# A change to a kernel

A Trainium2 kernel in raw Bass for eight cores. Each change is traced through the code before it is run; then its result is given, and at the end why.

## The inputs

From the reference program:

~~~python
D_MODEL = 1024
BATCH = 32
SEQ = 2048
DEPTH = 1
DEC_BATCH = 32
DEC_SEQ = 16
PAST_LEN = 2048
CHUNK = 64
LRU_WIDTH = D_MODEL // 2
ATTN_WIDTH = D_MODEL - LRU_WIDTH
HEAD_DIM = 64
N_HEADS = ATTN_WIDTH // HEAD_DIM
N_LRU_BLOCKS = 8
LRU_BLOCK = LRU_WIDTH // N_LRU_BLOCKS
CONV_WIDTH = 4
LRU_C = 8.0
LEFT_CHUNKS = 8
BAND = (LEFT_CHUNKS + 1) * CHUNK
MAX_REL = 128
D_FF = ((8 * D_MODEL // 3 + 255) // 256) * 256
IN_COLS = 2 * LRU_WIDTH + 3 * ATTN_WIDTH
EPS = 1e-6
CACHE_ROWS = min(LEFT_CHUNKS * CHUNK, PAST_LEN)
def setup_inputs(seed: int = 0) -> dict:
    key = jax.random.key(seed)
    ks = jax.random.split(key, 24)
    f32 = jnp.float32
    def nrm(k, shape, s):
        return s * jax.random.normal(k, shape, f32)
    u = jax.random.uniform(ks[14], (DEPTH, LRU_WIDTH), f32, 0.9, 0.999)
    s = u ** (1.0 / LRU_C)
    lam = jnp.log(s) - jnp.log1p(-s)
    return {
        'x_prompt': nrm(ks[0], (BATCH, SEQ, D_MODEL), 1.0),
        'x_sample': nrm(ks[1], (DEC_BATCH, DEC_SEQ, D_MODEL), 1.0),
        'state_conv': nrm(ks[2], (DEPTH, DEC_BATCH, CONV_WIDTH - 1, LRU_WIDTH), 1.0),
        'state_lru': nrm(ks[3], (DEPTH, DEC_BATCH, LRU_WIDTH), 0.5),
        'cache_k': nrm(ks[4], (DEPTH, DEC_BATCH, CACHE_ROWS, N_HEADS, HEAD_DIM), 1.0),
        'cache_v': nrm(ks[5], (DEPTH, DEC_BATCH, CACHE_ROWS, N_HEADS, HEAD_DIM), 1.0),
        'norm_mix': 1.0 + nrm(ks[6], (DEPTH, D_MODEL), 0.05),
        'w_in': nrm(ks[7], (DEPTH, D_MODEL, IN_COLS), D_MODEL ** -0.5),
        'conv_w': nrm(ks[8], (DEPTH, CONV_WIDTH, LRU_WIDTH), CONV_WIDTH ** -0.5),
        'conv_b': nrm(ks[9], (DEPTH, LRU_WIDTH), 0.02),
        'lru_wa': nrm(ks[10], (DEPTH, N_LRU_BLOCKS, LRU_BLOCK, LRU_BLOCK), LRU_BLOCK ** -0.5),
        'lru_ba': nrm(ks[11], (DEPTH, LRU_WIDTH), 0.02),
        'lru_wx': nrm(ks[12], (DEPTH, N_LRU_BLOCKS, LRU_BLOCK, LRU_BLOCK), LRU_BLOCK ** -0.5),
        'lru_bx': nrm(ks[13], (DEPTH, LRU_WIDTH), 0.02),
        'lru_lambda': lam,
        'rel_bias': nrm(ks[15], (DEPTH, N_HEADS, 2 * MAX_REL + 1), 0.1),
        'norm_lru_out': 1.0 + nrm(ks[16], (DEPTH, LRU_WIDTH), 0.05),
        'norm_attn_out': 1.0 + nrm(ks[17], (DEPTH, ATTN_WIDTH), 0.05),
        'w_out': nrm(ks[18], (DEPTH, D_MODEL, D_MODEL), D_MODEL ** -0.5),
        'norm_ffn': 1.0 + nrm(ks[19], (DEPTH, D_MODEL), 0.05),
        'w_gate': nrm(ks[20], (DEPTH, D_MODEL, D_FF), D_MODEL ** -0.5),
        'w_up': nrm(ks[21], (DEPTH, D_MODEL, D_FF), D_MODEL ** -0.5),
        'w_down': nrm(ks[22], (DEPTH, D_FF, D_MODEL), D_FF ** -0.5),
        'norm_final': 1.0 + nrm(ks[23], (D_MODEL,), 0.05),
    }
~~~

## The kernel

This version passes the check below. Parts that the changes do not touch are left out, as marked.

~~~python
import numpy as np
from contextlib import ExitStack
import concourse.bass as bass
import concourse.mybir as mybir
from concourse.bass_utils import run_bass_kernel_spmd
F32 = mybir.dt.float32
BF16 = mybir.dt.bfloat16
AF = mybir.ActivationFunctionType
ALU = mybir.AluOpType
D = 1024
LW = 512
DFF = 2816
NF = 22
INC = 2560
EPS = 1e-6
NEG = -30000.0
NCD = dict(allow_slow_non_contiguous=True)
C0 = 0.7978845608028654
C1 = 0.7978845608028654 * 0.044715
B_IN = [0, 1, 2, 3]
B_INV = 4
B_INK = 5
B_OUT = [6, 7]
B_GU = list(range(8, 19))
B_DN = list(range(19, 25))
NBLK = 25
NFW = 5
NMW = 5
NSLOTS = 66
NCAST = 14
SS1, R1, SS2, R2, SS3, R3, SSA, SL0, RL, SCA = (0, 4, 8, 12, 16, 20, 24, 28, 32, 36)
T1C, T2C, T3C, TAC, TLC, RS, SQL = (40, 44, 48, 52, 56, 60, 68)
IN_ORDER = {"p": [0, 1, 4, 5, 2, 3, 6, 7, 8, 9, 10, 11, 12, 13, 14, 15],
            "s": [8, 9, 10, 11, 12, 13, 14, 15, 0, 1, 4, 5, 2, 3, 6, 7]}
def tiles_of(NSEQ, SEQ, NS, DSEQ):
    NT = SEQ // 512
    tiles = []
    for s in range(NSEQ):
        for t in range(NT):
            tiles.append(dict(kind="p", s=s, t=t, nb=4, nr=128, ntok=512, nseg=1, L=512, last=(t == NT - 1),
                              row0=s * SEQ + t * 512, woff=(t % 2) * 512, vblk=[(4 * t + b) % 8 for b in range(4)]))
    tiles.append(dict(kind="s", s=0, t=0, nb=1, nr=NS * DSEQ, ntok=NS * DSEQ, nseg=NS, L=DSEQ, last=True, row0=0,
                      woff=512, vblk=[4]))
    return tiles
def casts_of(late_k):
    gu = [(g, i) for i in range(NF // 2) for g in "gu"]
    order = [("in", i) for i in (0, 2, 1, 3, 4, 5, 6, 7)] + [("v", 0), ("v", 1)] + [("out", i) for i in range(4)]
    ks, dn = [("k", 0), ("k", 1)], [("dn", half, i) for half in range(2) for i in range(6)]
    return order + (gu + dn + ks if late_k else gu[:16] + ks + gu[16:] + dn)
def cast_slots(n):
    at = [(0, -1)] * NCAST + [(0, s) for s in range(15, NSLOTS, 3)]
    return at + [(1, 2 * i) for i in range(n - len(at))]
def units_of(T, NS):
# ... lines 54 to 59 left out
    else:
        for sq in range(NS):
            for hg in range(2):
                out += [(sq, hg, cb, sq == 0 and cb == 0, False) for cb in range(4)]
        out += [(NS, hg, 4, False, True) for hg in range(2)]
    return out
def rounds_of(T, NS):
    us = units_of(T, NS)
    if T["kind"] == "s":
        return [[i, i + 1] for i in range(0, len(us), 2)] + [[]]
    out = []
    for i, (m, hg, kb, fst, lst) in enumerate(us):
        if fst or len(out[-1]) == 3:
            out.append([])
        out[-1].append(i)
    return out + [[]]
def plan_of(T, NS):
    plan = [[] for _ in range(NSLOTS)]
    def put(s, *step):
        plan[s].append(step)
# ... lines 80 to 131 left out
    if prompt:
        for i in range(len(rounds_of(T, NS))):
            first = [step for step in plan[34 + i] if step[0] in ("v", "o")]
            plan[34 + i] = first + [("att", i)] + [step for step in plan[34 + i] if step[0] not in ("v", "o")]
    return plan
def build(NSEQ, SEQ, NS, DSEQ=16):
    nc = bass.Bass("TRN2", target_bir_lowering=False)
    dt = lambda n, s, k="ExternalInput", d=F32: nc.dram_tensor(n, s, d, kind=k).ap()
    xp = dt("x_prompt", [NSEQ * SEQ, D])
    xs = dt("x_sample", [NS * DSEQ, D])
    state_conv = dt("state_conv", [NS, 3, LW])
# ... lines 143 to 163 left out
    O = "ExternalOutput"
# ... lines 165 to 176 left out
    tiles = tiles_of(NSEQ, SEQ, NS, DSEQ)
    J = len(tiles)
    BLK, UN, GRP, KV, LAST = [0], [0], [0], [0], [0]
# ... lines 180 to 185 left out
    GW = [8 * sum(T["last"] * T["nseg"] for T in tiles[:j]) for j in range(J + 1)]
# ... lines 187 to 190 left out
    def chunk(j, s):
        return ("gu"[s % 2], s // 2) if s < 2 * NF else ("d", (s - 2 * NF) // 11, (s - 2 * NF) % 11)
    fturn, mturn, mpos, xturn, fn, mn, mlast = {}, {}, {}, {}, [0] * 4, [0] * 3, 0
    f_loads, m_loads, now = [], [], 0
    def take_f(key, bank):
        fturn[key] = (bank, fn[bank])
        fn[bank] += 1
    def take_m(key, nbank):
        nonlocal mlast
        mlast = (mlast + 1) % nbank
        mturn[key] = (mlast, mn[mlast])
        mpos[key] = now
        mn[mlast] += 1
    xload_at = {}
    for p in range(J + 2):
        for s in range(NSLOTS):
            now += 1
            if p >= 2 and s < tiles[p - 2]["nb"]:
                xturn["n3", p - 2, s] = len(xturn)
            if p < J and 5 <= s < 5 + tiles[p]["nb"]:
                xload_at[p, s - 5] = now
            if 1 <= p <= J:
                j, ck = p - 1, chunk(p - 1, s)
# ... lines 214 to 219 left out
                        for b in range(tiles[j]["nb"]):
# ... lines 221 to 225 left out
            for step in mix(p, s):
# ... lines 227 to 235 left out
                        take_m(("s", p, i), nbank)
                if kind in ("sq1", "sq2"):
                    xturn["t" + kind[2], p, a[0]] = len(xturn)
                if kind == "ckx":
                    xturn["ck", p, a[0], a[1]] = len(xturn)
                if kind == "in" and a[0] % 2 == 0:
                    m_loads.append([(p, "in", a[0] // 2), ("in", p, a[0] + 1)])
                if kind in ("v", "k") and a[0] == 0:
                    for half in range(2):
                        m_loads.append([(p, kind, half), (kind, p, tiles[p]["nb"] - 1)])
                if kind == "o" and a == (0, 0):
                    for half in range(4):
                        m_loads.append([(p, "out", half), ("o", p, tiles[p]["nb"] - 1, 1)])
    xorder = list(xturn)
    casts = casts_of(SEQ >= 1536)
    cast_no = {key: i for i, key in enumerate(casts)}
    cast_at = cast_slots(len(casts))
    castpos = lambda key: NSLOTS * cast_at[cast_no[key]][0] + cast_at[cast_no[key]][1] + 9
    fslot = {l[0]: i for i, l in enumerate(f_loads)}
    mslot = {l[0]: i for i, l in enumerate(m_loads)}
    order = [(max(f_loads[i - NFW][2] if i >= NFW else 0, castpos(f_loads[i][0][1:]) if f_loads[i][0][0] == 0 else 0), 1,
              i, ("f", i)) for i in range(len(f_loads))]
    order += [(mpos[m_loads[i - NMW][1]] if i >= NMW else 0, 0, i, ("m", i)) for i in range(len(m_loads))]
    slot0 = xload_at[J - 1, 0] - 5
    order += [(slot0 + 5, -2, 0, ("state",))]
    for sq in range(NS):
        for half in range(2):
            order += [(slot0 + (28 + 7 * (sq - 1) + half if sq else 10), 2, half, ("ck", sq, half)),
                      (slot0 + (31 + 7 * (sq - 1) + half if sq else 10), 3, half, ("cv", sq, half))]
    order = [o[3] for o in sorted(order, key=lambda o: o[:3])]
    with ExitStack() as es:
        sb = lambda n, s, d=F32: es.enter_context(nc.sbuf_tensor(n, s, d))
        sem = lambda n: es.enter_context(nc.semaphore(n))
        fw = sb("fw", [128, NFW, 2048], BF16)
        mw = sb("mw", [128, NMW, 2048], BF16)
        X = sb("X", [128, 2, 4, D])
        actT = sb("actT", [128, 8, 512], BF16)
        ffnT = sb("ffnT", [128, 8, 512], BF16)
        hT = sb("hT", [128, NF, 512], BF16)
        tmp = sb("tmp", [128, 2, 4, 512])
        upre = sb("upre", [128, 4, 515])
        gbuf = sb("gbuf", [128, 4, 512])
        qT = sb("qT", [128, 8, 512], BF16)
        kT = sb("kT", [128, 4, 1024], BF16)
        vext = sb("vext", [128, 8, 8, 66], BF16)
        ucb = sb("ucb", [128, 2, 512], BF16)
        y2 = sb("y2", [128, 2, 512], BF16)
# ... lines 283 to 290 left out
        gfin = sb("gfin", [128, D])
        gw = sb("gw", [128, 2, 4, 128], BF16)
        ident = sb("ident", [128, 128], BF16)
        turned = sb("turned", [128, 128], BF16)
        ones = sb("ones", [128, 2], BF16)
        cst = sb("cst", [128, 64])
        st = sb("st", [128, 96])
        hprev = sb("hprev", [128, 4, 4])
        tails = sb("tails", [128, 2, 32])
        rowsT = sb("rowsT", [128, 2, 32])
        gains = sb("gains", [128, 3, 8])
        pp = lambda n: es.enter_context(nc.psum_tensor(n, [128, 512], F32))
        psF = [pp("psF%d" % i) for i in range(4)]
        psM = [pp("psM%d" % i) for i in range(3)]
        psO = pp("psO")
        CW = lambda j, c: cst[:, j * 4 + c: j * 4 + c + 1]
        CB = lambda c: cst[:, 16 + c: 17 + c]
        HBA = lambda c: cst[:, 20 + c: 21 + c]
        HBX = lambda c: cst[:, 24 + c: 25 + c]
        C8 = lambda c: cst[:, 28 + c: 29 + c]
        HC8 = lambda c: cst[:, 32 + c: 33 + c]
        EM05 = cst[:, 40:41]
        EP05 = cst[:, 41:42]
        s_x0, s_x = [sem("x0%d" % b) for b in range(4)], [sem("x%d" % b) for b in range(4)]
        s_ext, s_bias, s_gfin, g_mask, d_ident = sem("ext"), sem("bias"), sem("gfin"), sem("g_mask"), sem("d_ident")
        s_cast = [sem("cast%d" % i) for i in range(NCAST)]
        w_in_r = w_in.rearrange("(k p) c -> p k c", p=128)
        w_out_r = w_out.rearrange("(k p) c -> p k c", p=128)
        w_gu_r = {"g": w_gate.rearrange("(k p) c -> p k c", p=128), "u": w_up.rearrange("(k p) c -> p k c", p=128)}
        w_d_r = w_down.rearrange("(k p) c -> p k c", p=128)
        def scratch(key):
            kind, *i = key
            if kind == "dn":
                w = 2048 if i[1] < 5 else 1024
                return wsc[B_DN[i[1]]][:, i[0] * w:(i[0] + 1) * w]
            blk = {"in": B_IN[i[0] // 2 % 4], "v": B_INV, "k": B_INK, "out": B_OUT[i[0] // 2 % 2], "g": B_GU[i[0] % 11],
                   "u": B_GU[i[0] % 11]}[kind]
            h = {"g": 0, "u": 1}.get(kind, i[0] % 2)
            return wsc[blk][:, h * 2048:(h + 1) * 2048]
        def original(key):
            kind, *i = key
            if kind == "dn":
                return w_d_r[:, 4 * i[1]:min(4 * i[1] + 4, NF), i[0] * 512:(i[0] + 1) * 512]
            if kind in "gu":
                return w_gu_r[kind][:, :, i[0] * 256:(i[0] + 1) * 256]
            if kind == "in":
                return w_in_r[:, :, i[0] * 256:(i[0] + 1) * 256]
            if kind == "out":
                return w_out_r[:, 2 * i[0]:2 * i[0] + 2, :]
            c0 = 2048 if kind == "v" else 1536
            return w_in_r[:, 4 * i[0]:4 * i[0] + 4, c0:c0 + 512]
        def cast(g, n):
            if n >= NCAST:
                g.wait_ge(s_cast[n % NCAST], 16 * (n // NCAST))
            w = original(casts[n])
            g.dma_start(out=scratch(casts[n]).rearrange("p (k c) -> p k c", k=w.shape[1]), in_=w).then_inc(s_cast[n % NCAST], 16)
# ... lines 347 to 349 left out
        E8 = scr[0:8, 1, :]
        u_rows, u_misc, u_e8, u_cols, u_cst, u_gains = (sem("u_" + n) for n in ("rows", "misc", "e8", "cols", "cst", "gains"))
        u_clr, u_gst, u_id, u_half, u_lam, u_ext = (sem("u_" + n) for n in ("clr", "gst", "id", "half", "lam", "ext"))
        vectors = [(conv_w.rearrange("j (c p) -> (j c) p", p=128), 0)]
        vectors += [(w.rearrange("(c p) -> c p", p=128), r) for w, r in
                    [(conv_b, 16), (lru_ba, 20), (lru_bx, 24), (lru_lambda, 28),
                     (norm_mix, 32), (norm_ffn, 40), (norm_lru_out, 48), (norm_attn_out, 52)]]
        def setup_sync(sp):
            for w, r in vectors[5:]:
                if r == 32:
                    sp.wait_ge(u_clr, 1)
                sp.dma_start(out=rows[r:r + w.shape[0], :], in_=w).then_inc(u_rows, 16)
            for b in range(4):
                sp.dma_start(out=X[:, 0, b, :], in_=xp[b * 128:(b + 1) * 128, :]).then_inc(s_x0[b], 16)
            sp.wait_ge(u_ext, 2)
            sp.dma_start(out=ext, in_=E8[:, 0:400]).then_inc(s_ext, 16)
        def setup_gpsimd(g):
            for n in range(4):
# ... lines 368 to 428 left out
        block = es.enter_context(nc.Block())
        s_f = [sem("f%d" % i) for i in range(NFW)]
        s_m = [sem("m%d" % i) for i in range(NMW)]
        s_y = [sem("y%d" % b) for b in range(4)]
        s_k, s_v, s_state, s_tail = sem("k"), sem("v"), sem("state"), sem("tail")
        s_ck, s_cv = [sem("ck%d" % h) for h in range(2)], [sem("cv%d" % h) for h in range(2)]
        f_filled = [sem("f_filled%d" % i) for i in range(4)]
        f_taken = [sem("f_taken%d" % i) for i in range(4)]
        m_filled = [sem("m_filled%d" % i) for i in range(3)]
        m_taken = [sem("m_taken%d" % i) for i in range(3)]
        p_pv, p_dn = sem("p_pv"), sem("p_dn")
        a_sq1, a_ucb, a_gsq, a_e1, a_e2, a_tg, a_sqrt, a_sqA, a_sq2, a_tanh, a_sq3, a_cv = (
            sem("a_" + n) for n in ("sq1", "ucb", "gsq", "e1", "e2", "tg", "sqrt", "sqA", "sq2", "tanh", "sq3", "cv"))
        d_xs1, d_cv, d_iu, d_gl, d_b, d_scan, d_yl, d_rc, d_fin, d_ssl, d_yab, d_xs2, d_y, d_ck, d_tail, d_st = (
            sem("d_" + n) for n in ("xs1", "conv", "iu", "gl", "b", "scan", "yl", "rc", "fin", "ssl", "yab", "xs2", "y", "ck", "tail", "st"))
        g_t1, g_r1, g_hist, g_g1, g_g2, g_hp, g_y2, g_rl, g_sql, g_ta, g_sa, g_sca, g_t2, g_r2, g_t3, g_r3, g_z, g_w, g_si, g_yl = (
            sem("g_" + n) for n in ("t1", "r1", "hist", "g1", "g2", "hp", "y2", "rl", "sql", "ta", "sa", "sca", "t2",
                                    "r2", "t3", "r3", "z", "w", "si", "yl"))
        uv = lambda T, c: upre[:, c, 0:T["nseg"] * (3 + T["L"])].rearrange("p (s l) -> p s l", s=T["nseg"])
# ... lines 448 to 451 left out
        V = lambda T, c, k: tmp[:, c % 2, k - 1, 0:T["ntok"]]
        yv = lambda c: gbuf[:, c, :].bitcast(BF16)[:, 0:512]
        def kvst(T, which, b):
            if which == "k":
                return ya[0:T["nr"], b, :]
            return upre[0:T["nr"], b, 3:515] if T["kind"] == "p" else ya[0:T["nr"], 3, :]
# ... lines 458 to 460 left out
        CV = lambda sg: 12 * (sg % 2)
        HV = lambda sg: 24 + 4 * (sg % 2)
        def tail_views(conv, lru, nseg):
            out = []
            for kb in range((nseg + 1) // 2):
                n = min(2, nseg - 2 * kb)
                cr = conv[2 * kb:2 * kb + n].rearrange("s j (c p) -> (s j c) p", p=128)
                hr = lru[2 * kb:2 * kb + n].rearrange("s (c p) -> (s c) p", p=128)
                for g in range(4):
                    out.append((cr[:, 32 * g:32 * g + 32], rowsT[32 * g:32 * g + 12 * n, kb, :]))
                    out.append((hr[:, 32 * g:32 * g + 32], rowsT[32 * g + 24:32 * g + 24 + 4 * n, kb, :]))
            return out
        def wait_filled(e, key):
            e.wait_ge(m_filled[mturn[key][0]], mturn[key][1] + 1)
        def wait_taken(e, key):
            e.wait_ge(m_taken[mturn[key][0]], mturn[key][1] + 1)
        def wait_ffilled(e, key):
            e.wait_ge(f_filled[fturn[key][0]], fturn[key][1] + 1)
        def wait_ftaken(e, key):
            e.wait_ge(f_taken[fturn[key][0]], fturn[key][1] + 1)
        def wait_xsb(e, key):
            i = xturn[key] - 2
            if i >= 0:
                old = xorder[i]
                if old[0] == "n3":
                    e.wait_ge(a_sq3, BLK[old[1]] + old[2] + 1)
                else:
                    wait_filled(e, old)
        @block.tensor
        def _(pe):
            pe.wait_ge(d_ident, 1)
            def free(key):
                if mturn[key][1]:
                    pe.wait_ge(m_taken[mturn[key][0]], mturn[key][1])
                return mturn[key][0]
            def f_free(key):
                if fturn[key][1]:
                    pe.wait_ge(f_taken[fturn[key][0]], fturn[key][1])
                return fturn[key][0]
            def f_loaded(*blk):
                pe.wait_ge(s_f[fslot[blk] % NFW], 16 * (fslot[blk] // NFW + 1))
            def m_loaded(*blk):
                pe.wait_ge(s_m[mslot[blk] % NMW], 16 * (mslot[blk] // NMW + 1))
            def transposes(key, signal, at, nr):
                pe.wait_ge(signal, at)
                t = free(key)
                q = xturn[key] % 2
                for k in range(8):
                    i = pe.transpose(out=bf8(t)[:, k, 0:nr], in_=xsb[0:nr, q, k * 128:(k + 1) * 128],
                                     identity=ident[0:nr, 0:nr])
                i.then_inc(m_filled[t], 1)
            def feed_forward(j, s):
                T = tiles[j]
# ... lines 514 to 527 left out
                else:
# ... lines 529 to 535 left out
                    for b in range(nb):
# ... lines 537 to 542 left out
                        if c == 10:
                            i.then_inc(f_filled[t], 1)
                        elif b == nb - 1 and c % 2:
                            i.then_inc(p_dn, 1)
            def project(p, T, m):
                TS = slice(0, T["ntok"])
                if m == (8 if T["kind"] == "s" else 0):
                    for b in range(T["nb"]):
                        wait_taken(pe, ("t1", p, b))
                if m % 2 == 0:
                    m_loaded(p, "in", m // 2)
                wv = mw[:, mslot[p, "in", m // 2] % NMW, :].rearrange("p (k a c) -> p a k c", k=8, a=2)
                t = free(("in", p, m))
                for k in range(8):
                    i = pe.matmul(psM[t][:, TS], lhsT=wv[:, m % 2, k, :], rhs=actT[:, k, TS], start=(k == 0), stop=(k == 7))
                i.then_inc(m_filled[t], 1)
            def rows(p, T, which, b):
                nr = T["nr"]
                if b == 0:
                    m_loaded(p, which, 0)
                    m_loaded(p, which, 1)
                t = free((which, p, b))
                for k in range(8):
                    wv = mw[:, mslot[p, which, k // 4] % NMW, :].rearrange("p (k c) -> p k c", k=4)
                    i = pe.matmul(psM[t][0:nr, :], lhsT=actT[:, k, b * 128:b * 128 + nr], rhs=wv[:, k % 4, :],
                                  start=(k == 0), stop=(k == 7))
                i.then_inc(m_filled[t], 1)
            def gates(p, T, c):
                TS = slice(0, T["ntok"])
                pe.wait_ge(a_ucb, 4 * p + c + 1)
                for i in range(2):
                    t = free(("ga", p, c, i))
                    pe.matmul(psM[t][:, TS], lhsT=gw[:, i, c, :], rhs=ucb[:, c % 2, TS], start=True,
                              stop=True).then_inc(m_filled[t], 1)
            def squares(p, T, pr):
                nr = T["nr"]
                pe.wait_ge(g_y2, 4 * p + 2 * pr + 2)
                t = free(("ssl", p, pr))
                for b in range(T["nb"]):
                    for q in range(2):
                        i = pe.matmul(psM[t][0:nr, b:b + 1], lhsT=y2[:, q, b * 128:b * 128 + nr], rhs=ones[:, 0:1],
                                      start=(q == 0), stop=(q == 1), skip_group_check=True)
                i.then_inc(m_filled[t], 1)
            def scores(p, T, u):
# ... lines 587 to 599 left out
                for pair in range(2):
                    hp = hg * 2 + pair
                    i = pe.matmul(sv[0:nk, 2 * pair:2 * pair + 2, 0:ncol], lhsT=kT[:, hp, kcol:kcol + nk],
                                  rhs=qT[:, 2 * hp:2 * hp + 2, qs], start=(pair == 0), stop=(bias is None and pair == 1),
                                  skip_group_check=True)
                if bias is not None:
# ... lines 606 to 608 left out
            def values(p, T, u):
# ... lines 610 to 625 left out
                ov = o[:, 0:260].rearrange("p (h d) -> p h d", h=4)
                pu = pT0[:] if T["kind"] == "p" and kb == 0 else pT[:, (UN[p] + u) % 4, :]
                for jj in range(4):
                    i = pe.matmul(ov[0:w, jj, :], lhsT=pu[0:nk, jj * w:(jj + 1) * w],
                                  rhs=vext[0:nk, vb, hg * 4 + jj, 0:65], start=(fst and jj == 0), stop=(lst and jj == 3),
                                  skip_group_check=True)
                i.then_inc(p_pv, 1)
            def attention(p, T, i):
# ... lines 634 to 641 left out
                for u in rounds[p][i]:
                    if T["kind"] == "s" and u % 8 == 0 and u < 8 * NS:
                        for half in range(2):
                            wait_taken(pe, ("ck", p, u // 8, half))
                    scores(p, T, u)
            def y_transposes(p, T, b):
                nr = T["nr"]
                pe.wait_ge(d_yab, BLK[p] + b + 1)
                t = free(("tA", p, b))
                for hp in range(4):
                    i = pe.transpose(out=bf8(t)[:, hp, 0:nr], in_=yab[0:nr, b % 2, hp * 128:(hp + 1) * 128],
                                     identity=ident[0:nr, 0:nr])
                i.then_inc(m_filled[t], 1)
            def out(p, T, b, half):
                nr = T["nr"]
                if b == 0 and half == 0:
                    pe.wait_ge(g_yl, 4 * p + 4)
                    for i in range(4):
# ... lines 660 to 670 left out
            for p in range(J + 1):
                for s in range(NSLOTS):
                    if p:
                        feed_forward(p - 1, s)
                    for kind, *a in mix(p, s):
                        T = tiles[p]
# ... lines 677 to 694 left out
                        elif kind == "t2":
                            transposes(("t2", p, a[0]), d_xs2, BLK[p] + a[0] + 1, T["nr"])
        @block.scalar
        def _(a):
            setup_scalar(a)
            def feed_forward(j, s):
                ck, TS = chunk(j, s), slice(0, tiles[j]["ntok"])
                if ck[0] == "g":
                    f = ck[1]
                    wait_ffilled(a, ("g", j, f))
                    if NF * j + f >= 2:
                        wait_ftaken(a, ("u", j, f - 2) if f >= 2 else ("u", j - 1, NF + f - 2))
                    a.activation(out=scr[:, f % 2, TS], in_=psF[fbank(("g", j, f))][:, TS], func=AF.Tanh,
                                 scale=0.5).then_inc(a_tanh, 1)
            def square3(j, b):
                nr, q = tiles[j]["nr"], xturn["n3", j, b] % 2
                for half in range(2):
                    wait_ftaken(a, ("d", j, half, b))
                wait_xsb(a, ("n3", j, b))
                a.activation(out=xsb[0:nr, q, :], in_=X[0:nr, j % 2, b, :], func=AF.Square,
                             accum_out=st[0:nr, SS3 + b:SS3 + b + 1]).then_inc(a_sq3, 1)
            def square1(p, T, b):
                nr, q = T["nr"], xturn["t1", p, b] % 2
                if p:
                    a.wait_ge(s_x[b], 16 * p)
                else:
                    a.wait_ge(s_x0[b], 16)
                wait_xsb(a, ("t1", p, b))
                a.activation(out=xsb[0:nr, q, :], in_=X[0:nr, p % 2, b, :], func=AF.Square,
                             accum_out=st[0:nr, SS1 + b:SS1 + b + 1]).then_inc(a_sq1, 1)
            def project(p, T, m):
                TS, c, t = slice(0, T["ntok"]), m % 4, bank(("in", p, m))
                wait_filled(a, ("in", p, m))
                if m < 4:
                    if p:
                        a.wait_ge(g_hist, 4 * (p - 1) + c + 1)
                    if LAST[p]:
                        a.wait_ge(s_v, 16 * KV[p])
                    a.activation(out=uv(T, c)[:, :, 3:3 + T["L"]], in_=seg(T, psM[t][:, TS]),
                                 func=AF.Copy).then_inc(m_taken[t], 1)
                elif m < 8:
                    if p:
                        wait_filled(a, ("o", p - 1, tiles[p - 1]["nb"] - 1, 1))
                    a.activation(out=gbuf[:, c, TS], in_=psM[t][:, TS], func=AF.Copy).then_inc(m_taken[t], 1)
                elif m < 12:
                    a.activation(out=qT[0:64, 2 * c, TS], in_=psM[t][0:64, TS], func=AF.Copy)
                    a.activation(out=qT[64:128, 2 * c + 1, TS], in_=psM[t][64:128, TS],
                                 func=AF.Copy).then_inc(m_taken[t], 1)
                else:
                    a.activation(out=kT[:, c, T["woff"]:T["woff"] + T["ntok"]], in_=psM[t][:, TS],
# ... lines 745 to 759 left out
            def conv_copy(p, T, c):
                TS = slice(0, T["ntok"])
                a.wait_ge(d_cv, 16 * p + 4 * c + 4)
                if c >= 2:
                    wait_filled(a, ("ga", p, c - 2, 1))
                a.activation(out=ucb[:, c % 2, TS], in_=V(T, c, 4), func=AF.Copy).then_inc(a_ucb, 1)
            def gelu_square(p, T, c):
                TS = slice(0, T["ntok"])
                wait_taken(a, ("in", p, 4 + c))
                if 4 * p + c - 1 > 0:
                    a.wait_ge(d_b, 4 * p + c - 1)
                a.activation(out=V(T, c, 1), in_=gbuf[:, c, TS], func=AF.Square).then_inc(a_gsq, 1)
            def gelu_tanh(p, T, c):
                a.wait_ge(g_g2, 4 * p + c + 1)
                a.activation(out=V(T, c, 1), in_=V(T, c, 1), func=AF.Tanh).then_inc(a_tg, 1)
            def gates(p, T, c):
                TS = slice(0, T["ntok"])
# ... lines 777 to 790 left out
            def root(p, T, c):
                a.wait_ge(a_e2, 4 * p + c + 1)
                a.activation(out=V(T, c, 1), in_=V(T, c, 1), func=AF.Sqrt, bias=0.25, scale=-0.25).then_inc(a_sqrt, 1)
            def cached_keys(p, sq, half):
                t = bank(("ck", p, sq, half))
                wait_filled(a, ("ck", p, sq, half))
                for cbl in range(2):
                    c0 = (2 * half + cbl) * 128
                    i = a.activation(out=kT[:, :, c0:c0 + 128], in_=bf8(t)[:, cbl * 4:cbl * 4 + 4, :], func=AF.Copy)
                i.then_inc(m_taken[t], 1)
            def cached_values(p, sq, half):
                a.wait_ge(s_cv[half], 16 * (sq + 1))
                a.wait_ge(p_pv, UN[p] + 8 * sq)
                for cb in range(2):
                    a.activation(out=vext[:, 2 * half + cb, :, 0:64],
                                 in_=cstV(half)[:, cb, :].rearrange("p (h d) -> p h d", h=8), func=AF.Copy).then_inc(a_cv, 1)
# ... lines 807 to 831 left out
            def square_y(p, T, b):
                nr = T["nr"]
                a.wait_ge(d_fin, GRP[p] + 2 * b + 2)
                if BLK[p] + b >= 1:
                    a.wait_ge(a_sqA, BLK[p] + b)
                a.activation(out=yab[0:nr, b % 2, :], in_=ya[0:nr, b, :], func=AF.Square,
                             accum_out=st[0:nr, SSA + b:SSA + b + 1]).then_inc(a_sqA, 1)
            def square2(p, T, b):
                nr, q = T["nr"], xturn["t2", p, b] % 2
                for half in range(2):
                    wait_taken(a, ("o", p, b, half))
                wait_xsb(a, ("t2", p, b))
                a.activation(out=xsb[0:nr, q, :], in_=X[0:nr, p % 2, b, :], func=AF.Square,
                             accum_out=st[0:nr, SS2 + b:SS2 + b + 1]).then_inc(a_sq2, 1)
            for p in range(J + 2):
                for s in range(NSLOTS):
                    if p >= 2 and s < tiles[p - 2]["nb"]:
                        square3(p - 2, s)
                    if 1 <= p <= J:
                        feed_forward(p - 1, s)
                    for kind, *x in mix(p, s):
                        T = tiles[p]
# ... lines 854 to 881 left out
        def _(v):
            setup_vector(v)
            def feed_forward(j, s):
                T, ck, TS = tiles[j], chunk(j, s), slice(0, tiles[j]["ntok"])
                nb, nr = T["nb"], T["nr"]
                if ck[0] == "u":
# ... lines 888 to 894 left out
                    v.scalar_tensor_tensor(out=hT[:, f, TS], in0=s0, scalar=0.5, in1=psF[tu][:, TS], op0=ALU.mult,
                                           op1=ALU.mult).then_inc(f_taken[tu], 1)
                elif ck[0] == "d" and ck[2] == 10:
                    half = ck[1]
                    for b in range(nb):
# ... lines 900 to 903 left out
            def final(j, b):
                nr = tiles[j]["nr"]
                v.wait_ge(s_gfin, 16)
                v.wait_ge(g_r3, BLK[j] + b + 1)
                v.scalar_tensor_tensor(out=X[0:nr, j % 2, b, :], in0=X[0:nr, j % 2, b, :], scalar=st[0:nr, R3 + b:R3 + b + 1],
                                       in1=gfin[0:nr, :], op0=ALU.mult, op1=ALU.mult).then_inc(d_y, 1)
            def scale(key, rcol, ready, at, done, par, nr, b):
                v.wait_ge(ready, at)
                v.tensor_scalar(out=xsb[0:nr, xturn[key] % 2, :], in0=X[0:nr, par, b, :],
                                scalar1=st[0:nr, rcol + b:rcol + b + 1], scalar2=None, op0=ALU.mult).then_inc(done, 1)
            def gained(key, dst, gain, nr, b):
                t = bank(key)
                wait_filled(v, key)
                n = gain.shape[1]
                v.tensor_tensor(out=dst[:, :, b * 128:b * 128 + nr], in0=bf8(t)[:, 0:n, 0:nr],
                                in1=gain.unsqueeze(2).to_broadcast([128, n, nr]),
                                op=ALU.mult).then_inc(m_taken[t], 1)
            def conv(p, T, c):
                L = T["L"]
# ... lines 923 to 936 left out
            def gelu(p, T, c):
                TS = slice(0, T["ntok"])
                v.wait_ge(a_tg, 4 * p + c + 1)
                v.scalar_tensor_tensor(out=gbuf[:, c, TS], in0=V(T, c, 1), scalar=1.0, in1=gbuf[:, c, TS], op0=ALU.add,
                                       op1=ALU.mult).then_inc(d_gl, 1)
            def gate(p, T, c):
                wait_taken(v, ("ga", p, c, 1))
                v.wait_ge(d_cv, 16 * p + 4 * c + 4)
                v.scalar_tensor_tensor(out=V(T, c, 2), in0=V(T, c, 2), scalar=1.0, in1=V(T, c, 4), op0=ALU.add,
                                       op1=ALU.mult).then_inc(d_iu, 1)
            def scan(p, T, c):
                TS = slice(0, T["ntok"])
# ... lines 949 to 963 left out
            def tail(p, T):
                v.wait_ge(g_w, GW[p + 1])
                if LAST[p]:
                    v.wait_ge(s_tail, 16 * 8 * LAST[p])
                v.transpose(out=rowsT[:], in_=tails[:]).then_inc(d_tail, 1)
            def state():
                v.wait_ge(s_state, 16 * 8 * ((NS + 1) // 2))
                v.transpose(out=tails[:], in_=rowsT[:]).then_inc(d_st, 1)
            def sum_squares(p, T, pr):
                nb, nr, t = T["nb"], T["nr"], bank(("ssl", p, pr))
                wait_filled(v, ("ssl", p, pr))
                if pr == 0:
                    v.tensor_scalar(out=st[0:nr, SL0:SL0 + nb], in0=psM[t][0:nr, 0:nb], scalar1=1.0 / LW, scalar2=EPS,
                                    op0=ALU.mult, op1=ALU.add).then_inc(m_taken[t], 1)
                else:
                    wait_taken(v, ("ssl", p, 0))
                    v.scalar_tensor_tensor(out=st[0:nr, TLC:TLC + nb], in0=psM[t][0:nr, 0:nb], scalar=1.0 / LW,
                                           in1=st[0:nr, SL0:SL0 + nb], op0=ALU.mult, op1=ALU.add).then_inc(m_taken[t], 1)
# ... lines 982 to 997 left out
            def scale_y(p, T, b):
                nr = T["nr"]
                v.wait_ge(g_sca, BLK[p] + b + 1)
                if b >= 2:
                    wait_filled(v, ("tA", p, b - 2))
                v.tensor_scalar(out=yab[0:nr, b % 2, :], in0=ya[0:nr, b, :], scalar1=st[0:nr, SCA + b:SCA + b + 1],
                                scalar2=None, op0=ALU.mult).then_inc(d_yab, 1)
            def residual(p, T, b, half):
                nr, t = T["nr"], bank(("o", p, b, half))
                xh = X[0:nr, p % 2, b, half * 512:(half + 1) * 512]
                wait_filled(v, ("o", p, b, half))
                v.scalar_tensor_tensor(out=xh, in0=psM[t][0:nr, :], scalar=st[0:nr, RL + b:RL + b + 1], in1=xh,
                                       op0=ALU.mult, op1=ALU.add).then_inc(m_taken[t], 1)
            def cached_keys(p, sq, half):
                q = xturn["ck", p, sq, half] % 2
                v.wait_ge(s_ck[half], 16 * (sq + 1))
                wait_xsb(v, ("ck", p, sq, half))
                v.tensor_copy(out=xsb[:, q, :].rearrange("p (cb f) -> p cb f", cb=2), in_=cstK(half)).then_inc(d_ck, 1)
            for p in range(J + 2):
                for s in range(NSLOTS):
# ... lines 1018 to 1020 left out
                    if 1 <= p <= J:
                        feed_forward(p - 1, s)
                    if p >= 2 and 1 <= s <= tiles[p - 2]["nb"]:
                        final(p - 2, s - 1)
                    for kind, *x in mix(p, s):
                        T = tiles[p]
# ... lines 1027 to 1038 left out
                        elif kind == "ssl":
                            sum_squares(p, T, x[0])
                        elif kind == "tail" and T["last"]:
                            tail(p, T)
                        elif kind == "state":
                            state()
                        elif kind == "ckx":
                            cached_keys(p, x[0], x[1])
                        elif kind == "att" and x[0]:
                            for u in rounds[p][x[0] - 1]:
                                finish(p, T, u)
# ... lines 1050 to 1054 left out
                            residual(p, T, x[0], x[1])
                        elif kind == "xs2":
                            scale(("t2", p, x[0]), R2, g_r2, BLK[p] + x[0] + 1, d_xs2, p % 2, T["nr"], x[0])
                        elif kind == "t2":
                            if p and x[0] == 0:
                                wait_ffilled(v, ("u", p - 1, NF - 1))
                            gained(("t2", p, x[0]), ffnT, gains[:, 1, :], T["nr"], x[0])
        @block.gpsimd
        def _(g):
            setup_gpsimd(g)
            def rsqrt(nr, ss, tc, rc, ready, at, mid, done):
                g.wait_ge(ready, at)
                g.tensor_scalar(out=st[0:nr, tc:tc + 1], in0=st[0:nr, ss:ss + 1], scalar1=1.0 / D, scalar2=EPS, op0=ALU.mult,
                                op1=ALU.add).then_inc(mid, 1)
                g.wait_ge(mid, at)
                g.tensor_tensor(out=st[0:nr, rc:rc + 1], in0=st[0:nr, tc:tc + 1], in1=EM05[0:nr, :], op=ALU.pow).then_inc(done, 1)
            def store(j, b):
                T = tiles[j]
                nr, r0 = T["nr"], T["row0"] + b * 128
                g.wait_ge(d_y, BLK[j] + b + 1)
                g.dma_start(out=(y_prompt if T["kind"] == "p" else y_sample)[r0:r0 + nr, :],
                            in_=X[0:nr, j % 2, b, :]).then_inc(s_y[b], 16)
            def load_x(p, T, b):
                if p >= 2:
                    g.wait_ge(s_y[b], 16 * (p - 1))
                r0 = T["row0"] + b * 128
                g.dma_start(out=X[0:T["nr"], p % 2, b, :], in_=(xp if T["kind"] == "p" else xs)[r0:r0 + T["nr"], :]
                            ).then_inc(s_x[b], 16)
            def history(p, T, c):
                if T["last"]:
                    wait_taken(g, ("in", p, c))
                    if c == 0 and LAST[p]:
                        g.wait_ge(d_tail, LAST[p])
                    if T["kind"] == "s":
                        g.wait_ge(g_si, 3 * ((NS + 1) // 2))
                    for sg in range(T["nseg"]):
                        g.tensor_copy(out=tails[:, sg // 2, CV(sg):CV(sg) + 12].rearrange("p (j c) -> p j c", c=4)[:, :, c],
                                      in_=uv(T, c)[:, sg, T["L"]:T["L"] + 3]).then_inc(g_w, 1)
                if T["kind"] == "p":
                    g.wait_ge(d_cv, 16 * p + 4 * c + 4)
                    if T["last"]:
                        g.memset(upre[:, c, 0:3], 0.0).then_inc(g_hist, 1)
                    else:
                        g.tensor_copy(out=upre[:, c, 0:3], in_=upre[:, c, 512:515]).then_inc(g_hist, 1)
            def rows(p, T, which, b):
                if T["last"]:
                    wait_taken(g, (which, p, b))
                    if T["kind"] == "p":
                        dst = (prompt_v if which == "v" else prompt_k)[T["s"]][b * 128:(b + 1) * 128, :]
                    else:
                        dst = (sample_v if which == "v" else sample_k)[:, :]
                    g.dma_start(out=dst, in_=kvst(T, which, b)).then_inc(s_k if which == "k" else s_v, 16)
            def gelu_poly(p, T, c):
                V1 = V(T, c, 1)
                g.wait_ge(a_gsq, 4 * p + c + 1)
                g.tensor_scalar(out=V1, in0=V1, scalar1=C1, scalar2=C0, op0=ALU.mult, op1=ALU.add).then_inc(g_g1, 1)
                g.wait_ge(g_g1, 4 * p + c + 1)
                g.tensor_tensor(out=V1, in0=V1, in1=gbuf[:, c, 0:T["ntok"]], op=ALU.mult).then_inc(g_g2, 1)
# ... lines 1113 to 1132 left out
            def lru_scale(p, T):
                nb, nr = T["nb"], T["nr"]
                wait_taken(g, ("ssl", p, 1))
                g.tensor_tensor(out=st[0:nr, RL:RL + nb], in0=st[0:nr, TLC:TLC + nb],
                                in1=EM05[0:nr, :].to_broadcast([nr, nb]), op=ALU.pow).then_inc(g_rl, 1)
                g.tensor_tensor(out=st[0:nr, SQL:SQL + nb], in0=st[0:nr, TLC:TLC + nb],
                                in1=EP05[0:nr, :].to_broadcast([nr, nb]), op=ALU.pow).then_inc(g_sql, 1)
            def attention_scale(p, T, b):
                nr, n = T["nr"], BLK[p] + b + 1
                g.wait_ge(a_sqA, n)
                g.tensor_scalar(out=st[0:nr, TAC + b:TAC + b + 1], in0=st[0:nr, SSA + b:SSA + b + 1], scalar1=1.0 / LW,
                                scalar2=EPS, op0=ALU.mult, op1=ALU.add).then_inc(g_ta, 1)
                g.wait_ge(g_ta, n)
                g.tensor_tensor(out=st[0:nr, SCA + b:SCA + b + 1], in0=st[0:nr, TAC + b:TAC + b + 1], in1=EM05[0:nr, :],
                                op=ALU.pow).then_inc(g_sa, 1)
                g.wait_ge(g_sa, n)
                g.wait_ge(g_sql, p + 1)
                g.tensor_tensor(out=st[0:nr, SCA + b:SCA + b + 1], in0=st[0:nr, SCA + b:SCA + b + 1],
                                in1=st[0:nr, SQL + b:SQL + b + 1], op=ALU.mult).then_inc(g_sca, 1)
            def tail(p, T):
                g.wait_ge(d_tail, LAST[p] + 1)
                conv, lru = (prompt_conv, prompt_lru) if T["kind"] == "p" else (sample_conv, sample_lru)
                s0 = T["s"] if T["kind"] == "p" else 0
                for dst, src in tail_views(conv[s0:s0 + T["nseg"]], lru[s0:s0 + T["nseg"]], T["nseg"]):
                    g.dma_start(out=dst, in_=src).then_inc(s_tail, 16)
            def state(p):
                g.wait_ge(d_st, 1)
                g.wait_ge(g_hist, 4 * p)
                g.wait_ge(g_hp, 4 * p)
                g.wait_ge(s_v, 16 * KV[p])
                for kb in range((NS + 1) // 2):
                    for s2 in range(2):
                        sg = 2 * kb + s2
                        g.tensor_copy(out=upre[:, :, sg * 19:sg * 19 + 3],
                                      in_=tails[:, kb, CV(sg):CV(sg) + 12].rearrange("p (j c) -> p c j", c=4)).then_inc(g_si, 1)
                    g.tensor_copy(out=hprev[:, :, 2 * kb:2 * kb + 2],
                                  in_=tails[:, kb, 24:32].rearrange("p (s c) -> p c s", s=2)).then_inc(g_si, 1)
            def clear(p, u):
                U = UN[p] + u
                g.wait_ge(p_pv, U - 3)
                g.memset(pT[:, U % 4, 0:256], 0.0).then_inc(g_z, 1)
            def bias_tables():
                g.wait_ge(s_ext, 16)
                for i, base in enumerate([129, 1]):
                    g.dma_start(out=biasT[:, i, :, :],
                                in_=bass.AP(tensor=ext.tensor, offset=base, ap=[[1, 128], [400, 8], [1, 128]])).then_inc(s_bias, 16)
                for s in range(4):
                    g.dma_start(out=biasN[16 * s:16 * s + 16, :, 48 - 16 * s:64 - 16 * s],
                                in_=bass.AP(tensor=ext.tensor, offset=113, ap=[[1, 16], [400, 8], [1, 16]])).then_inc(s_bias, 16)
            for p in range(J + 2):
                for s in range(NSLOTS):
                    if (p, s) == (0, 14):
                        bias_tables()
                    if (p, s) == (0, 33):
                        g.wait_ge(s_bias, 16 * 6)
                        g.memset(biasT[0:64, 1, :, 0:64], NEG).then_inc(g_mask, 1)
                    if (p, s) in cast_at:
                        cast(g, cast_at.index((p, s)))
                    if p >= 2 and s < tiles[p - 2]["nb"]:
                        n = BLK[p - 2] + s + 1
                        rsqrt(tiles[p - 2]["nr"], SS3 + s, T3C + s, R3 + s, a_sq3, n, g_t3, g_r3)
                    if p >= 2 and 1 <= s <= tiles[p - 2]["nb"]:
                        store(p - 2, s - 1)
                    if 1 <= p < J and 5 <= s < 5 + tiles[p]["nb"]:
                        load_x(p, tiles[p], s - 5)
                    for kind, *x in mix(p, s):
                        T = tiles[p]
                        if kind == "sq1":
                            rsqrt(T["nr"], SS1 + x[0], T1C + x[0], R1 + x[0], a_sq1, BLK[p] + x[0] + 1, g_t1, g_r1)
                        elif kind == "conv":
                            history(p, T, x[0])
                        elif kind in ("v", "k"):
                            rows(p, T, kind, x[0])
                        elif kind == "gelA":
                            gelu_poly(p, T, x[0])
                        elif kind == "scan":
                            after_scan(p, T, x[0])
                        elif kind == "rl":
                            lru_scale(p, T)
                        elif kind == "att" and T["kind"] == "s":
                            for u in rounds[p][x[0]]:
                                if units[p][u][0] < NS:
                                    clear(p, u)
                        elif kind == "tail" and T["last"]:
                            tail(p, T)
                        elif kind == "state":
                            state(p)
# ... lines 1220 to 1223 left out
            for b in range(4):
                g.wait_ge(s_y[b], 16 * (J if b == 0 else J - 1))
            g.wait_ge(s_tail, 16 * 8 * (LAST[J - 1] + (NS + 1) // 2))
            g.wait_ge(s_k, 16 * KV[J])
            g.wait_ge(s_v, 16 * KV[J])
        @block.sync
        def _(sp):
            setup_sync(sp)
            for what, *x in order:
                if what == "f":
                    (j, kind, *at), _, _ = f_loads[x[0]]
                    if x[0] >= NFW:
                        last = f_loads[x[0] - NFW][1]
                        if isinstance(last, int):
                            sp.wait_ge(p_dn, last)
                        else:
                            wait_ffilled(sp, last)
                    w = scratch((kind, *at))
                    if j == 0:
                        sp.wait_ge(s_cast[cast_no[kind, *at] % NCAST], 16 * (cast_no[kind, *at] // NCAST + 1))
                    sp.dma_start(out=fw[:, x[0] % NFW, 0:w.shape[1]], in_=w).then_inc(s_f[x[0] % NFW], 16)
                elif what == "m":
                    (p, kind, i), _ = m_loads[x[0]]
                    if x[0] >= NMW:
                        wait_filled(sp, m_loads[x[0] - NMW][1])
                    if p == min(q for q in range(J) if (q, kind, i) in mslot):
                        sp.wait_ge(s_cast[cast_no[kind, i] % NCAST], 16 * (cast_no[kind, i] // NCAST + 1))
                    sp.dma_start(out=mw[:, x[0] % NMW, :], in_=scratch((kind, i))).then_inc(s_m[x[0] % NMW], 16)
                elif what == "state":
                    sp.wait_ge(s_tail, 16 * 8 * LAST[J - 1])
                    sp.wait_ge(d_tail, LAST[J - 1])
                    for src, dst in tail_views(state_conv, state_lru, NS):
                        sp.dma_start(out=dst, in_=src).then_inc(s_state, 16)
                elif what == "ck":
                    sq, half = x
                    if sq:
                        sp.wait_ge(d_ck, 2 * (sq - 1) + half + 1)
                    elif J >= 3:
                        sp.wait_ge(s_y[1 + half], 16 * (J - 2))
                    sp.dma_start(out=cstK(half), in_=cache_k[sq][half * 256:(half + 1) * 256, :].rearrange("(c p) f -> p c f", p=128)
                                 ).then_inc(s_ck[half], 16)
                elif what == "cv":
                    sq, half = x
                    if sq:
                        sp.wait_ge(a_cv, 4 * (sq - 1) + 2 * half + 2)
                    elif half == 0 and J >= 3:
                        sp.wait_ge(s_y[3], 16 * (J - 2))
                    elif half == 1:
                        sp.wait_ge(d_yab, BLK[J - 1])
                    sp.dma_start(out=cstV(half), in_=cache_v[sq][half * 256:(half + 1) * 256, :].rearrange("(c p) f -> p c f", p=128)
                                 ).then_inc(s_cv[half], 16)
    return nc
_CACHE = {}
def kernel(**inputs):
    NC = 8
    B, SEQ, _ = inputs["x_prompt"].shape
    DB, DSEQ, _ = inputs["x_sample"].shape
    NSEQ = B // NC
    NS = DB // NC
# ... lines 1283 to 1303 left out
    R = res.results
# ... lines 1305 to 1317 left out
~~~

## The check

Each version is built for the chip and then run in the instruction-level simulator with its race detector on. The run must end, and the outputs must be finite and agree with the reference within bounds. A version can fail by a data race, a semaphore race, a deadlock, NaN or inf, wrong values, a read of memory that it has not written, or a refusal by the build. The simulator fills memory that was never written with NaN and refuses most reads of bytes that still belong to an earlier tile.

## Change 1, to the kernel above

~~~diff
--- before.py
+++ after.py
@@ -256,6 +256,7 @@
     order = [(max(f_loads[i - NFW][2] if i >= NFW else 0, castpos(f_loads[i][0][1:]) if f_loads[i][0][0] == 0 else 0), 1,
               i, ("f", i)) for i in range(len(f_loads))]
     order += [(mpos[m_loads[i - NMW][1]] if i >= NMW else 0, 0, i, ("m", i)) for i in range(len(m_loads))]
+    order += [(xload_at[1, b] - NSLOTS // 2, -1, b, ("x", b)) for b in range(tiles[1]["nb"])]
     slot0 = xload_at[J - 1, 0] - 5
     order += [(slot0 + 5, -2, 0, ("state",))]
     for sq in range(NS):
@@ -311,7 +312,7 @@
         HC8 = lambda c: cst[:, 32 + c: 33 + c]
         EM05 = cst[:, 40:41]
         EP05 = cst[:, 41:42]
-        s_x0, s_x = [sem("x0%d" % b) for b in range(4)], [sem("x%d" % b) for b in range(4)]
+        s_x0, s_x1, s_x = ([sem("x%s%d" % (n, b)) for b in range(4)] for n in ("first", "second", ""))
         s_ext, s_bias, s_gfin, g_mask, d_ident = sem("ext"), sem("bias"), sem("gfin"), sem("g_mask"), sem("d_ident")
         s_cast = [sem("cast%d" % i) for i in range(NCAST)]
         w_in_r = w_in.rearrange("(k p) c -> p k c", p=128)
@@ -715,10 +716,10 @@
                              accum_out=st[0:nr, SS3 + b:SS3 + b + 1]).then_inc(a_sq3, 1)
             def square1(p, T, b):
                 nr, q = T["nr"], xturn["t1", p, b] % 2
-                if p:
-                    a.wait_ge(s_x[b], 16 * p)
+                if p >= 2:
+                    a.wait_ge(s_x[b], 16 * (p - 1))
                 else:
-                    a.wait_ge(s_x0[b], 16)
+                    a.wait_ge((s_x0, s_x1)[p][b], 16)
                 wait_xsb(a, ("t1", p, b))
                 a.activation(out=xsb[0:nr, q, :], in_=X[0:nr, p % 2, b, :], func=AF.Square,
                              accum_out=st[0:nr, SS1 + b:SS1 + b + 1]).then_inc(a_sq1, 1)
@@ -1075,8 +1076,7 @@
                 g.dma_start(out=(y_prompt if T["kind"] == "p" else y_sample)[r0:r0 + nr, :],
                             in_=X[0:nr, j % 2, b, :]).then_inc(s_y[b], 16)
             def load_x(p, T, b):
-                if p >= 2:
-                    g.wait_ge(s_y[b], 16 * (p - 1))
+                g.wait_ge(s_y[b], 16 * (p - 1))
                 r0 = T["row0"] + b * 128
                 g.dma_start(out=X[0:T["nr"], p % 2, b, :], in_=(xp if T["kind"] == "p" else xs)[r0:r0 + T["nr"], :]
                             ).then_inc(s_x[b], 16)
@@ -1193,7 +1193,7 @@
                         rsqrt(tiles[p - 2]["nr"], SS3 + s, T3C + s, R3 + s, a_sq3, n, g_t3, g_r3)
                     if p >= 2 and 1 <= s <= tiles[p - 2]["nb"]:
                         store(p - 2, s - 1)
-                    if 1 <= p < J and 5 <= s < 5 + tiles[p]["nb"]:
+                    if 2 <= p < J and 5 <= s < 5 + tiles[p]["nb"]:
                         load_x(p, tiles[p], s - 5)
                     for kind, *x in mix(p, s):
                         T = tiles[p]
@@ -1249,6 +1249,9 @@
                     if p == min(q for q in range(J) if (q, kind, i) in mslot):
                         sp.wait_ge(s_cast[cast_no[kind, i] % NCAST], 16 * (cast_no[kind, i] // NCAST + 1))
                     sp.dma_start(out=mw[:, x[0] % NMW, :], in_=scratch((kind, i))).then_inc(s_m[x[0] % NMW], 16)
+                elif what == "x":
+                    b, r0 = x[0], tiles[1]["row0"] + x[0] * 128
+                    sp.dma_start(out=X[:, 1, b, :], in_=xp[r0:r0 + 128, :]).then_inc(s_x1[b], 16)
                 elif what == "state":
                     sp.wait_ge(s_tail, 16 * 8 * LAST[J - 1])
                     sp.wait_ge(d_tail, LAST[J - 1])
~~~

### Trace

1. The hunks in order.
 - `order` gains four entries `("x", b)`, keyed `(xload_at[1, b] - NSLOTS // 2, -1, b)`.
 - Semaphores: `s_x0`, `s_x` become `s_x0`, `s_x1`, `s_x`, which adds four.
 - `square1`: its load wait becomes `s_x[b] >= 16*(p-1)` for p >= 2, else `s_x0` or `s_x1` at 16.
 - `load_x`: the wait on `s_y[b]` becomes unconditional.
 - Pool main loop: `load_x` is called from p = 2, not p = 1.
 - Sync block: a new branch loads `X[:, 1, b, :]` from `xp` and increments `s_x1[b]` by 16.

2. Shapes. The inputs give BATCH 32 and SEQ 2048 over 8 cores, so NSEQ = 4 and four 512-token tiles per sequence. There are 16 prompt tiles and one sample tile, so J = 17. `tiles[1]` is a prompt with s = 0, t = 1, `row0` = 512, nb = 4, nr = 128. The new DMA reads `xp` rows 512..639, 640..767, 768..895 and 896..1023. Each goes to `X[:, 1, b, :]`, [128, 1024] fp32 on both sides. Parity 1 is `p % 2` for p = 1. These are the bytes and rows that the removed `load_x(1, ...)` handled. There is no cast, so the sync queue is legal under the Trainium skill's DMA page, which reserves casts for GpSimd.

3. Position in `order`. `now` rises by one per slot, so `xload_at[1, 0]` = 66 + 6 = 72, and the entries land at 39, 40, 41 and 42. The sort uses `o[:3]`, all integers. Second field -1 differs from 0, 1, 2, 3 and -2, and b separates the four, so the ordering is well defined. The addition stands before `order = [o[3] for o in sorted(...)]`.

4. Semaphore names and number. Names become `xfirst0`.., `xsecond0`.. and `x0`..`x3`; they do not collide with each other, nor with `ext`. The generator unpacks into exactly three lists of four. The printed declarations total 12 x-semaphores + 5 + 14 + 12 + 10 + 4 + 4 + 4 + 14 + 2 + 12 + 16 + 20 = 129, well below the skill's 256.

5. Counts on `s_x[b]`. Increments now begin at p = 2. At p = 2, one load gives 16 and the wait is 16*(2-1) = 16. At p = 9, loads 2..9 make eight, 128, and the wait is 16*8 = 128. At p = 16 only b = 0 loads: fifteen loads, 240, wait 240. Blocks 1..3 end at p = 15 with 224, wait 224. For p = 1, `(s_x0, s_x1)[1][b]` picks `s_x1[b]`, one DMA of 16. For p = 0 it picks `s_x0[b]`, filled by `setup_sync`. Each new semaphore has one increment source, so no other DMA can meet its wait.

6. Could two loads on `s_x[b]` be in flight together and fill a wait early? Pool runs `rsqrt(... a_sq1, BLK[p] + x[0] + 1 ...)` in pass p-1 before `load_x(p)`. That `a_sq1` comes from `square1(p-1, b)`, which waited for the load of p-1. Thus load p-1 has landed before load p is issued.

7. The now unconditional `g.wait_ge(s_y[b], 16 * (p - 1))`. The first call is p = 2, value 16: the store of tile 0. `store(p - 2, s - 1)` is issued at slots 1..4 of pass 2, ahead of `load_x` at slots 5..8 on the same engine. At p = 3 the value is 32, which includes the store of tile 1, so the reload of parity 1 follows every use of the early-loaded data.

8. Does the earlier write meet a live user of `X[:, 1]`? The first tile with parity 1 is tile 1 itself. Tile 0 uses `X[0:nr, 0, b, :]` in `square1`, `scale`, `residual`, `square2` and `final`. The cached-key staging waits `s_y[1 + half]` at 16*(J-2), and its view definitions are left out. It is issued at `slot0 + 10`, in pass 16, and cannot meet an access from pass 0. The addresses therefore do not matter here.

9. Could setup staging lie in `X[:, 1]`? `setup_gpsimd` and the lines around `rows` are partly left out. What orders SP past setup? From the sixth mw load on, SP runs `wait_filled(sp, m_loads[x[0] - NMW][1])`. For the first reuse this is `("in", 0, 1)`. That matmul reads `actT` after `wait_taken(pe, ("t1", p, b))`, so DVE ran `gained` after its setup. The chain also passes ACT's `square1` and Pool's `rsqrt`, both after those engines' setup calls. Whether this reuse sorts before 39 depends on `plan_of`, partly left out; the printed lines show no user of parity 1 there. No conflict follows from printed code.

10. Who reads the new bytes? ACT's `square1(1, b)` waits for full 16 on `s_x1[b]`, matching the skill's rule that only the full count means landed. DVE's `scale` waits `g_r1`, behind `a_sq1`; `residual` comes later in that chain. No printed reader bypasses it.

11. Can SP block for ever? The `x` branch has no wait. SP reaches it after entries keyed at most 39, whose fills and casts belong to pass-0 slots. `square1(1, b)` is what needs `s_x1`; its removed load stood at pass 1, slots 5..8, so the SP entries precede it by 33 slots. A prior SP entry needing tile 1's square would have a key after 72. No cycle forms.

12. Removed Pool call. At p = 1 the old `load_x` had no wait, since `if p >= 2` was false, so no ordering leaves with it. The final drains use `s_y`, `s_tail`, `s_k` and `s_v`, none altered.

13. Forecast. No fault was found. The riskiest access is SP's unguarded early write of `X[:, 1, b, :]`; its consumer is closed by `a.wait_ge((s_x0, s_x1)[p][b], 16)`, and its reload by `s_y[b]` at 32. Residual doubt is the omitted setup staging. The version is expected to pass.

Verdict before the run: it passes the check (chance of passing: 88 in 100).

### Result

The version passed the check. It also gave the right result on a Trainium2 chip.

## Why change 1 passed

A near version failed with a semaphore race:

~~~text
SemaphoreRace: Activation (I-23263) waits for semaphore $100 x00 >= 16, which can be met by SP (I-38008) (incremented it to 16) and also by SP (I-38014) (incremented it to 32): on hardware the wait may pass after either.
~~~

From that version to this one:

~~~diff
--- before.py
+++ after.py
@@ -257,5 +257,5 @@
               i, ("f", i)) for i in range(len(f_loads))]
     order += [(mpos[m_loads[i - NMW][1]] if i >= NMW else 0, 0, i, ("m", i)) for i in range(len(m_loads))]
-    order += [(0, -1, b, ("x", b)) for b in range(tiles[1]["nb"])]
+    order += [(xload_at[1, b] - NSLOTS // 2, -1, b, ("x", b)) for b in range(tiles[1]["nb"])]
     slot0 = xload_at[J - 1, 0] - 5
     order += [(slot0 + 5, -2, 0, ("state",))]
@@ -313,5 +313,5 @@
         EM05 = cst[:, 40:41]
         EP05 = cst[:, 41:42]
-        s_x0, s_x = [sem("x0%d" % b) for b in range(4)], [sem("x%d" % b) for b in range(4)]
+        s_x0, s_x1, s_x = ([sem("x%s%d" % (n, b)) for b in range(4)] for n in ("first", "second", ""))
         s_ext, s_bias, s_gfin, g_mask, d_ident = sem("ext"), sem("bias"), sem("gfin"), sem("g_mask"), sem("d_ident")
         s_cast = [sem("cast%d" % i) for i in range(NCAST)]
@@ -720,5 +720,5 @@
                     a.wait_ge(s_x[b], 16 * (p - 1))
                 else:
-                    a.wait_ge(s_x0[b], 16 * (p + 1))
+                    a.wait_ge((s_x0, s_x1)[p][b], 16)
                 wait_xsb(a, ("t1", p, b))
                 a.activation(out=xsb[0:nr, q, :], in_=X[0:nr, p % 2, b, :], func=AF.Square,
@@ -1252,5 +1252,5 @@
                 elif what == "x":
                     b, r0 = x[0], tiles[1]["row0"] + x[0] * 128
-                    sp.dma_start(out=X[:, 1, b, :], in_=xp[r0:r0 + 128, :]).then_inc(s_x0[b], 16)
+                    sp.dma_start(out=X[:, 1, b, :], in_=xp[r0:r0 + 128, :]).then_inc(s_x1[b], 16)
                 elif what == "state":
                     sp.wait_ge(s_tail, 16 * 8 * LAST[J - 1])
~~~

The easiest break was the count that tells ScalarE tile 0's rows have landed. Tile 1's early load is a second SP DMA with no wait in its branch, so nothing there orders it after the wait in `square1(0, b)` or after the increments that this wait counts. This version keeps the two apart: `setup_sync` increments `s_x0[b]`, the new branch increments `s_x1[b]`, and `a.wait_ge((s_x0, s_x1)[p][b], 16)` waits on the one belonging to its tile. Each has a single source of 16. The diff also moves the new entries from key 0, the front of `order`, to keys 39 to 42; the separate semaphores remove the shared count wherever the entries stand.

The near version put both loads on `s_x0[b]` and waited `16 * (p + 1)`. The message names `x00`, which is `s_x0[0]`. Its I-38008 is likely the `setup_sync` load of `X[:, 0, 0, :]`, I-38014 the tile 1 load of `X[:, 1, 0, :]`, and I-23263 likely the wait for 16 in `square1(0, 0)`.

The deciding rule is the message's: one wait that different increments can meet. The Trainium skill's DMA page agrees: of two DMAs in flight on one semaphore, the later one's early engine completions can fill the count, so ScalarE could square rows not yet landed. The near version on a chip is not run.

The trace in hindsight. The forecast was right. Step 5 decided it: "Each new semaphore has one increment source", with 16 on `s_x1[b]`, and 16, 128 and 240 on `s_x[b]`, all of which recount. The 129 semaphores and keys 39 to 42 recount too. Step 11 is false in "entries keyed at most 39": the fourth load's key is 42, so entries keyed up to 41 precede it; the 33-slot lead stands for every b. Step 12 is false in "no ordering leaves with it": the removed call had no wait of its own, but it stood in Pool's program order behind all that Pool had waited for in pass 0, and the load on SP does not inherit that order. Steps 6, 9 and 11 leaned on the left-out step plan, and step 10 on left-out dispatch lines for `scale`. The pass settles step 9's doubt, for this run, that setup staging might meet `X[:, 1]`, and the question of a stall in step 11.

To carry over. When a load moves to another queue and runs ahead of its old place, check that each increment of its completion semaphore that a wait does not count is ordered after that wait or after the increments that the wait counts: only one set of increments may be able to reach the waited total.
